# A change to a kernel

A Trainium2 kernel in raw Bass. Each change is traced through the code before it is run; then its result is given, and at the end why.

## The inputs

From the reference program:

~~~python
D_MODEL = 1024
BATCH = 1
SEQ = 1024
DEPTH = 1
CHUNK = 64
QBLK = 128
N_MEM = 256
HEAD_DIM = 64
FOX_HEADS = 8
FOX_W = FOX_HEADS * HEAD_DIM
SWA_HEADS = 8
SWA_KV_HEADS = 2
SWA_Q_W = SWA_HEADS * HEAD_DIM
SWA_KV_W = SWA_KV_HEADS * HEAD_DIM
WINDOW = 128
WINDOW_CHUNKS = WINDOW // CHUNK
MEM_HEADS = 4
MEM_HEAD_DIM = 128
MEM_W = MEM_HEADS * MEM_HEAD_DIM
N_BRANCH = 3
ROPE_THETA = 10000.0
D_FF = ((8 * D_MODEL + 3 * 256 - 1) // (3 * 256)) * 256
EPS = 1e-6
IN_SPLITS = (FOX_W, FOX_W, FOX_W, FOX_HEADS, SWA_Q_W, SWA_KV_W, SWA_KV_W, MEM_W, N_BRANCH * D_MODEL)
D_IN = sum(IN_SPLITS)
kernel_name = 'hybrid_fox_swa_memxattn_gated_block'
_drawn_inputs = setup_inputs
def setup_inputs(seed: int = 0) -> dict:
    key = jax.random.key(seed)
    ks = jax.random.split(key, 20)
    f32 = jnp.float32
    def nrm(k, shape, fan_in):
        return jax.random.normal(k, shape, f32) * (fan_in ** -0.5)
    def gain(k, dim):
        return 1.0 + 0.05 * jax.random.normal(k, (DEPTH, dim), f32)
    return {
        'x': jax.random.normal(ks[0], (BATCH, SEQ, D_MODEL), f32),
        'mem': jax.random.normal(ks[1], (BATCH, N_MEM, D_MODEL), f32),
        'g_mix_pre': gain(ks[2], D_MODEL),
        'g_mix_post': gain(ks[3], D_MODEL),
        'w_in': nrm(ks[4], (DEPTH, D_MODEL, D_IN), D_MODEL),
        'b_fgate': 3.0 + 0.5 * jax.random.normal(ks[5], (DEPTH, FOX_HEADS), f32),
        'b_branch': 0.02 * jax.random.normal(ks[6], (DEPTH, N_BRANCH * D_MODEL), f32),
        'sinks': 0.5 * jax.random.normal(ks[7], (DEPTH, SWA_HEADS), f32),
        'g_mem': gain(ks[8], D_MODEL),
        'w_mem_kv': nrm(ks[9], (DEPTH, D_MODEL, 2 * MEM_W), D_MODEL),
        'w_o_fox': nrm(ks[10], (DEPTH, FOX_W, D_MODEL), FOX_W),
        'w_o_swa': nrm(ks[11], (DEPTH, SWA_Q_W, D_MODEL), SWA_Q_W),
        'w_o_mem': nrm(ks[12], (DEPTH, MEM_W, D_MODEL), MEM_W),
        'w_out': nrm(ks[13], (DEPTH, D_MODEL, D_MODEL), D_MODEL),
        'g_ffn_pre': gain(ks[14], D_MODEL),
        'g_ffn_post': gain(ks[15], D_MODEL),
        'w_ffn_in': nrm(ks[16], (DEPTH, D_MODEL, 2 * D_FF), D_MODEL),
        'w_ffn_out': nrm(ks[17], (DEPTH, D_FF, D_MODEL), D_FF),
    }
def setup_inputs(seed=0):
    import zlib
    import numpy as np
    out = dict(_drawn_inputs(seed))
    spreads = {}
    factors = {'b_branch': 8.0, 'sinks': 64.0, 'g_mem': 2.951}
    for name, (base, spread) in spreads.items():
        noise = np.random.default_rng([zlib.crc32(name.encode()), seed]).standard_normal(out[name].shape)
        drawn = base * np.exp(spread * noise) if base else spread * noise
        out[name] = __import__('jax').numpy.asarray(drawn.astype(out[name].dtype))
    for name, factor in factors.items():
        out[name] = (out[name] * factor).astype(out[name].dtype)
    return out
~~~

## The kernel

This version passes the check below. Parts that the changes do not touch are left out, as marked.

~~~python
from contextlib import ExitStack
import numpy as np
import concourse.bass as bass
from concourse import mybir
F32, F32R, BF16 = mybir.dt.float32, mybir.dt.float32r, mybir.dt.bfloat16
ALU, ACT, AX = mybir.AluOpType, mybir.ActivationFunctionType, mybir.AxisListType
P = 128
D = 1024
S = 1024
KD = D // P
NT = S // P
HALF = 512
# ... lines 13 to 19 left out
FOX, SWA, MEM = 0, 1, 2
# ... lines 21 to 24 left out
    def sb(self, name, shape, dtype=F32, side=None):
        return self.stack.enter_context(self.nc.sbuf_tensor(name, shape, dtype, side=side))
    def ps(self, name, shape, dtype=F32):
        return self.stack.enter_context(self.nc.psum_tensor(name, shape, dtype))
    def sem(self, name):
        made = self.nc.alloc_semaphore(name)
        Kit.sems.append(made)
        return made
# ... lines 33 to 37 left out
def f32(ap):
    return ap.bitcast(F32)
# ... lines 40 to 52 left out
class Projection:
    def __init__(self, kit, T, name, nb, turns, col, before=None):
        self.T, self.nb, self.turns, self.col, self.before = T, nb, turns, col, before
# ... lines 56 to 73 left out
    def split_high(self, act, turn, b):
# ... lines 75 to 79 left out
        act.activation(W.view(W.hi, b), W.view(W.raw, b), ACT.Copy).then_inc(W.hi_ready, 1)
    def split_low(self, dve, turn, b):
        W = self.W
        dve.wait_ge(W.hi_ready, turn * self.nb + b + 1)
        dve.tensor_tensor(W.view(W.lo, b), W.view(W.raw, b), f32(W.view(W.hi, b)),
                          ALU.subtract).then_inc(W.lo_ready, 1)
    def project(self, pe, turn, first, last):
        W, T = self.W, self.T
        if isinstance(turn, int) and turn == 0 and first == 0 < last and self.before:
            had = self.before
            if had.before:
                pe.wait_ge(had.kept, had.turns * 2 * had.nb + 2)
        for n in range(first, last):
            b, half, k = n // (2 * KD), (n // KD) % 2, n % KD
            if n % (2 * KD) == 0:
                pe.wait_ge(W.lo_ready, turn * self.nb + b + 1)
            if k == 0:
                pe.wait_ge(self.kept, turn * (2 * self.nb) + 2 * b + half + 1)
# ... lines 98 to 102 left out
    def keep(self, act, turn, n):
        act.wait_ge(self.done, turn * (2 * self.nb) + n + 1)
        act.activation(self.T.raw[:, n // 2, HALF * (n % 2):HALF * (n % 2 + 1)], self.T.proj_ps[:, n % 2, :],
                       ACT.Copy).then_inc(self.kept, 1)
    def swap_halves(self, sp, turn, b):
        raw, rot = self.T.raw, self.T.rot
        sp.wait_ge(self.kept, (turn * self.nb + b) * 2 + 2 + 2)
        for q in range(4):
            sp.dma_start(rot[32 * q:32 * q + 32, b, :], raw[32 * (q ^ 1):32 * (q ^ 1) + 32, b, :])\
                .then_inc(self.rot_loaded[b], 16)
    def rope(self, pool, turn, b):
        raw, rot = self.T.raw[:, b, :], self.T.rot[:, b, :]
        pool.wait_ge(self.rot_loaded[b], 64 * (turn + 1))
        pool.tensor_tensor(raw, raw, self.T.rope[:, 0, :], ALU.mult).then_inc(self.roped, 1)
        pool.tensor_tensor(rot, rot, self.T.rope[:, 1, :], ALU.mult).then_inc(self.roped, 1)
        pool.wait_ge(self.roped, (turn * self.nb + b) * 3 + 2)
        pool.tensor_tensor(raw, raw, rot, ALU.add).then_inc(self.roped, 1)
def normalise_stage(nc, T):
    with ExitStack() as stack:
        kit = Kit(nc, stack)
# ... lines 123 to 129 stand in the diff
        turned_ps = kit.ps("turned_ps", [P, 4, HALF])
        kv_ps = kit.ps("kv_ps", [P, 2, HALF])
        loaded = [kit.sem(f"nat_loaded{i}") for i in range(4)]
# ... lines 133 to 139 left out
        W = Weights(kit, "wkv", 3, D, T.w_raw, T.w_hi, T.w_lo)
# ... lines 141 to 148 left out
        def _(sp):
# ... lines 150 to 154 left out
            for t, (src, *_) in enumerate(tiles):
# ... lines 156 to 158 left out
                if t == 0:
                    sp.dma_start(gains[:, 0, :], T.d["g_mem"][0:1, :].to_broadcast([P, D])).then_inc(g_loaded, 16)
                    sp.dma_start(T.ident[:], T.d["ident"]).then_inc(consts_loaded, 16)
                if t == 1:
                    sp.dma_start(gains[:, 1, :], T.d["g_mix_pre"][0:1, :].to_broadcast([P, D])).then_inc(g_loaded, 16)
# ... lines 164 to 167 left out
        def _(act):
# ... lines 169 to 174 left out
            def split_w(n):
# ... lines 176 to 178 left out
                act.activation(W.view(W.hi, n % 3), W.view(W.raw, n % 3), ACT.Copy).then_inc(W.hi_ready, 1)
            def keep_kv(n):
                act.wait_ge(kv_done, n + 1)
                act.activation(T.mem_kv[:, n, :], kv_ps[:, n % 2, 0:N_MEM], ACT.Copy).then_inc(kv_kept, 1)
            square(0)
            square(1)
            for t, (_, _, hi, _, at) in enumerate(tiles):
# ... lines 186 to 189 left out
                for b in range(2):
                    act.wait_ge(turned, 2 * t + b + 1)
                    act.activation(hi[:, 4 * b:4 * b + 4, P * at:P * (at + 1)],
                                   turned_ps[:, (2 * t + b) % 4, :].rearrange("p (c n) -> p c n", c=4),
                                   ACT.Copy).then_inc(hi_done, 1)
# ... lines 195 to 207 left out
        def _(dve):
# ... lines 209 to 217 left out
            for t, (_, _, hi, lo, at) in enumerate(tiles):
                if t < n_kv:
                    dve.wait_ge(W.hi_ready, t + 1)
                    dve.tensor_tensor(W.view(W.lo, t % 3), W.view(W.raw, t % 3), f32(W.view(W.hi, t % 3)),
                                      ALU.subtract).then_inc(W.lo_ready, 1)
                if t + 1 < n_tiles:
                    scale(t + 1)
                for b in range(2):
                    dve.wait_ge(hi_done, 2 * t + b + 1)
                    cut = (slice(None), slice(4 * b, 4 * b + 4), slice(P * at, P * (at + 1)))
                    dve.tensor_tensor(lo[cut],
                                      turned_ps[:, (2 * t + b) % 4, :].rearrange("p (c n) -> p c n", c=4),
                                      f32(hi[cut]), ALU.subtract).then_inc(lo_done, 1)
# ... lines 231 to 262 left out
def shared_stage(nc, T):
    with ExitStack() as stack:
        kit = Kit(nc, stack)
        blocks = [COL["flog"], COL["sk"], COL["sv"]]
        nb = len(blocks)
        mine = Projection(kit, T, "sh", nb, 1, lambda turn, b: blocks[b])
        W, done = mine.W, mine.done
        mq = T.projection[MEM] = Projection(kit, T, "mem", 2, 2, lambda turn, b: COL["mq"] + (2 * turn + b) * P, mine)
        ps = kit.ps("shared_ps", [P, 2, 2, HALF])
        turn_ps = kit.ps("shared_turn_ps", [P, 2, HALF])
        nh = 8
        z, az, ez, sp_, lf, ones, cum, cum8 = (kit.sb(n, [nh, S]) for n in (
# ... lines 275 to 281 stand in the diff
        kept = kit.sem("shared_kept")
        rot_loaded, roped = kit.sem("shared_rot_loaded"), kit.sem("shared_roped")
        mem_hi_done, mem_done = kit.sem("mem_hi_done"), kit.sem("mem_split_done")
# ... lines 285 to 288 left out
        def _(sp):
            for n in range(nb):
# ... lines 291 to 297 left out
            for q in range(4):
                sp.dma_start(rot[32 * q:32 * q + 32, :], raw[32 * (q ^ 1):32 * (q ^ 1) + 32, 0, :])\
# ... lines 300 to 306 left out
        def _(act):
# ... lines 308 to 310 left out
            act.activation(T.mk_hi[:], T.mem_kv[:, 0:4, :], ACT.Copy).then_inc(mem_hi_done, 1)
            for b in range(2):
                act.wait_ge(turned, b + 1)
                act.activation(T.mv_hi[:, 2 * b:2 * b + 2, :, :],
                               turn_ps[:, b, :].rearrange("p (h t d) -> p h t d", h=2, t=2),
                               ACT.Copy).then_inc(mem_hi_done, 1)
# ... lines 317 to 326 left out
            for n in range(2):
                for h in range(2):
                    act.wait_ge(done, 2 * (n + 1) + h + 1)
                    act.activation(raw[:, n, HALF * h:HALF * (h + 1)], ps[:, 1 - n, h, :],
                                   ACT.Copy).then_inc(kept, 1)
# ... lines 332 to 334 left out
            for kv in range(2):
                for half in range(2):
                    act.activation(T.k1[64 * half:64 * half + 64, kv, :], raw[64 * kv:64 * kv + 64, 0, :],
                                   ACT.Copy).then_inc(k_hi, 1)
            for b in range(2):
                act.wait_ge(turned, 2 + b + 1)
                act.activation(T.v[:, :, 4 * b:4 * b + 4, 0, :],
                               turn_ps[:, b, :].rearrange("p (t h d) -> p h t d", t=4, h=2),
                               ACT.Copy).then_inc(v_hi, 1)
# ... lines 344 to 346 left out
        def _(dve):
# ... lines 348 to 351 left out
            dve.tensor_tensor(T.mk_lo[:], T.mem_kv[:, 0:4, :], f32(T.mk_hi[:]), ALU.subtract).then_inc(mem_done, 1)
            for b in range(2):
                dve.wait_ge(mem_hi_done, b + 2)
                dve.tensor_tensor(T.mv_lo[:, 2 * b:2 * b + 2, :, :],
                                  turn_ps[:, b, :].rearrange("p (h t d) -> p h t d", h=2, t=2),
                                  f32(T.mv_hi[:, 2 * b:2 * b + 2, :, :]), ALU.subtract).then_inc(mem_done, 1)
            dve.wait_ge(small_loaded, 48)
            dve.tensor_scalar(T.sink_raw[:], T.sink[:], 1.0 / T.scale[SWA], None, ALU.mult).then_inc(mem_done, 1)
            dve.wait_ge(gate_act, 4)
            dve.scalar_tensor_tensor(out=lf[:], in0=z[:], scalar=0.0, in1=sp_[:],
                                     op0=ALU.min, op1=ALU.subtract).then_inc(gate_dve, 1)
# ... lines 363 to 365 left out
            dve.tensor_scalar(cum8[:], cum[:], -1.0 / T.scale[FOX], None, ALU.mult).then_inc(gate_dve, 2)
# ... lines 367 to 370 left out
            dve.tensor_tensor(rot[:], rot[:], T.rope[:, 1, :], ALU.mult).then_inc(roped, 1)
            dve.wait_ge(roped, 2)
            dve.tensor_tensor(raw[:, 0, :], raw[:, 0, :], rot[:], ALU.add).then_inc(roped, 1)
            for kv in range(2):
                dve.wait_ge(k_hi, 2 * kv + 2)
                rows = slice(64 * kv, 64 * kv + 64)
                for half in range(2):
                    dve.tensor_tensor(T.k2[64 * half:64 * half + 64, kv, :], raw[rows, 0, :],
                                      f32(T.k1[rows, kv, :]), ALU.subtract).then_inc(k_done, 1)
            for b in range(2):
                dve.wait_ge(v_hi, b + 1)
                dve.tensor_tensor(T.v[:, :, 4 * b:4 * b + 4, 1, :],
                                  turn_ps[:, b, :].rearrange("p (t h d) -> p h t d", t=4, h=2),
                                  f32(T.v[:, :, 4 * b:4 * b + 4, 0, :]), ALU.subtract).then_inc(v_done, 1)
        @block.tensor
        def _(pe):
# ... lines 387 to 393 left out
            for n in range(nb):
# ... lines 395 to 407 left out
            for b in range(2):
                for t in range(4):
                    at = P * (4 * b + t)
# ... lines 411 to 417 stand in the diff
    turns = {FOX: 4, SWA: 2, MEM: 2}[branch]
    nb = {FOX: 3, SWA: 2, MEM: 2}[branch]
    heads = {FOX: 2, SWA: 4, MEM: 2}[branch]
    chunks = {FOX: 1, SWA: 2, MEM: 2}[branch]
    units = [(a, g) for a in range(heads) for g in range(NT // 2)]
    NU = len(units)
    NQ = 2 * NU
    def keys(i):
        return {FOX: (0, i + 1), SWA: (max(i - 1, 0), i + 1), MEM: (0, 2)}[branch]
# ... lines 427 to 449 left out
    maxima_of = [len(x) if branch == FOX or w[0] != w[1] else 1 for x, w in zip(pieces, widths)]
    first_bank = [sum(banks_of[:n]) for n in range(NU + 1)]
    first_max = [sum(maxima_of[:n]) for n in range(NU + 1)]
    NB, NM = first_bank[NU], first_max[NU]
    RS = 3
    STEPS = NU + 4
    PROBS = 3
    bank = lambda it, n: (n if branch == FOX else it * NB + n) % RS
    unit_of_chunk = NU // chunks
    places, start_groups = 2 * (NU + 2), START[branch]
    def plan(n_blocks):
        left = n_blocks * 2 * KD - start_groups
        fill_at = [start_groups + (left * p) // places for p in range(places + 1)]
        split_before = {b: max(0, next(t for t in range(STEPS) if fill_at[2 * t + 2] > 2 * KD * b) - 2)
                        for b in range(n_blocks)}
        return fill_at, split_before
# ... lines 466 to 473 stand in the diff
        kept, raw, roped = own.kept, T.raw, own.roped
        coming = None
        if branch == MEM:
            coming = T.projection[SWA] = Projection(kit, T, "swa", 2, 2,
                                                    lambda turn, b: COL["sq"] + (2 * turn + b) * P, own)
        if branch == SWA:
            coming = T.projection[FOX] = Projection(
                kit, T, "fox", 3, 4, lambda turn, b: turn * P + (COL["fq"], COL["fk"], COL["fv"])[b], own)
        prob = kit.sb(name + "_prob", [P, PROBS, 2, S if branch == FOX else 2 * P])
# ... lines 483 to 489 stand in the diff
        top = kit.sb(name + "_top", [P, 2, 2, 2])
        top2 = kit.sb(name + "_top2", [P, 2, 2])
        if branch == MEM:
            q_hi, q_lo = (kit.sb("mem_" + n, [P, heads, S], F32R) for n in ("q_hi", "q_lo"))
            k_hi, k_lo, v_hi, v_lo = T.mk_hi, T.mk_lo, T.mv_hi, T.mv_lo
        else:
            q_both = kit.sb(name + "_q", [P, heads, S], F32R)
        if branch == SWA:
            k1, k2, v = T.k1, T.k2, T.v
        if branch == FOX:
            k1 = kit.sb("fox_k1", [P, 2, S], F32R)
            k2 = kit.sb("fox_k2", [P, S], F32R)
            v = kit.sb("fox_v", [P, 2, NT, 2, HD], F32R)
            cum_b = kit.sb("fox_cum", [P, 2, S])
        score_ps = kit.ps(name + "_score_ps", [P, RS, HALF])
        turn_ps = kit.ps(name + "_turn_ps", [P, 2, HALF])
        out_ps = kit.ps(name + "_out_ps", [P, HALF])
        act_unpacked = kit.sem(name + "_act_unpacked")
        dve_unpacked = kit.sem(name + "_dve_unpacked")
        v_turned = kit.sem(name + "_v_turned")
        scored = kit.sem(name + "_scored")
        maxed = kit.sem(name + "_maxed")
        topped = kit.sem(name + "_topped")
        negated = kit.sem(name + "_negated")
        exped = kit.sem(name + "_exped")
# ... lines 515 to 520 left out
        pt_lo_done = kit.sem(name + "_pt_lo_done")
        pv_done = kit.sem(name + "_pv_done")
        lower_kept = kit.sem(name + "_lower_kept")
        out_done = kit.sem(name + "_out_done")
        stored = [kit.sem(f"{name}_stored{c}") for c in range(chunks)]
        cum_loaded = [kit.sem(f"{name}_cum_loaded{a}") for a in range(2)]
        waited = kit.sem(name + "_waited")
        ACT_U = {FOX: 6, SWA: 4, MEM: 2}[branch]
        DVE_U = {FOX: 8, SWA: 4, MEM: 2}[branch]
        ACT_EARLY, DVE_EARLY = {FOX: (2, 3), SWA: (2, 2), MEM: (1, 1)}[branch]
        ACT_LATE, DVE_LATE = 2 * ACT_EARLY, 2 * DVE_EARLY
        out_dram = T.out_dram[branch]
        block = stack.enter_context(nc.Block())
        def over_turns(engine, body):
            if turns > 2:
                with engine.Fori(0, turns - 1) as it:
                    body(it, own, it + 1)
            else:
                for it in range(turns - 1):
                    body(it, own, it + 1)
            body(turns - 1, coming, 0)
        @block.sync
        def _(sp):
            for c in range(chunks):
                sp.sem_inc(stored[c], 1)
            def load_cum(turn, a, wait):
                sp.wait_ge(maxed, wait)
                sp.dma_start(cum_b[:, a, :], T.cum_dram[bass.ds(turn * 2 + a, 1), :].to_broadcast([P, S]))\
                    .then_inc(cum_loaded[a], 16)
            def body(it, nxt, turn, later, later_turn):
                if branch == FOX:
                    load_cum(it, 1, it * NM + RS)
                if branch == SWA:
                    own.swap_halves(sp, it, 1)
                for b in range(later.nb if later else 0):
                    later.load(sp, later_turn, b)
                    if b == 1 and nxt.rot_loaded:
                        nxt.swap_halves(sp, turn, 0)
                if branch == FOX and nxt:
                    load_cum(turn, 0, it * NM + first_max[NU // 2] + RS)
                for c in range(chunks):
                    sp.wait_ge(out_done, it * NU + (c + 1) * unit_of_chunk + 1)
                    sp.dma_start(out_dram[bass.ds(P * (it * chunks + c), P), :], out_sb[:, c, :])\
                        .then_inc(stored[c], 16)
            if branch == FOX:
                load_cum(0, 0, RS)
            if turns > 2:
                with sp.Fori(0, turns - 2) as it:
# ... lines 569 to 576 stand in the diff
                act.sem_inc(coming.kept, 2)
            act.sem_inc(exped, 2 * RS)
            def unpack(it, c):
                if c == 1:
                    act.wait_ge(scored, it * NB + 1)
                rows, swapped = slice(64 * c, 64 * c + 64), slice(64 - 64 * c, P - 64 * c)
                if branch == FOX:
                    act.wait_ge(kept, it * 2 * nb + 4 + 2)
                    act.activation(q_both[rows, c, :], raw[rows, 0, :], ACT.Copy).then_inc(act_unpacked, 1)
                    act.activation(k1[swapped, c, :], raw[rows, 1, :], ACT.Copy).then_inc(act_unpacked, 1)
                if branch == SWA:
                    act.wait_ge(roped, (it * nb + c + 1) * 3)
                    for h in range(2):
                        act.activation(q_both[64 * h:64 * h + 64, 2 * c + h, :], raw[64 * h:64 * h + 64, c, :],
                                       ACT.Copy).then_inc(act_unpacked, 1)
                if branch == MEM:
                    act.wait_ge(kept, (it * nb + c) * 2 + 2 + 2)
                    act.activation(q_hi[:, c, :], raw[:, c, :], ACT.Copy).then_inc(act_unpacked, 1)
            def unpack_values(it):
                act.wait_ge(pv_done, it * NU + 1)
                for b in range(2):
                    act.wait_ge(v_turned, it * 2 + b + 1)
                    act.activation(v[:, :, 4 * b:4 * b + 4, 0, :],
                                   turn_ps[:, b, :].rearrange("p (t h d) -> p h t d", t=4, h=2),
                                   ACT.Copy).then_inc(act_unpacked, 1)
            def exp(it, u):
                act.wait_ge(negated, it * NU + u + 1)
                for q in range(2):
                    i = 2 * units[u][1] + q
                    nk = P * (keys(i)[1] - keys(i)[0])
                    p = prob[:, u % PROBS, q, 0:nk]
                    n, c = bank(it, first_bank[u]), 2 * P * q
                    act.activation(p, p if branch == FOX else score_ps[:, n, c:c + nk], ACT.Exp,
                                   bias=neg[:, u % 2, q:q + 1], scale=scale,
                                   accum_out=den[:, u % 2, q:q + 1]).then_inc(exped, 1)
                if branch == SWA:
                    head = heads * it + units[u][0]
                    act.activation(esink[:, u % 2, :], neg[:, u % 2, :], ACT.Exp,
                                   bias=T.sink[:, head:head + 1]).then_inc(sunk, 1)
            def split_hi(it, u):
                for s, pack in enumerate(packs[u]):
                    n, w = first_pack[u] + s, width_of(pack)
                    act.wait_ge(turned, it * NS + n + 1)
                    act.activation(pt_hi[:, u % 2, s, 0:w], turn_ps[:, n % 2, 0:w], ACT.Copy).then_inc(pt_hi_done, 1)
            def keep_lower(it, u):
                if branch != MEM:
                    act.wait_ge(pv_done, it * NU + u + 2)
                    act.activation(tmp[:, u % 2, :], out_ps[64:P, 0:2 * P], ACT.Copy).then_inc(lower_kept, 1)
            def body(it, nxt, turn):
                fill_at, split_before = plan(nxt.nb) if nxt else (None, None)
                kept_halves = 0
# ... lines 628 to 639 stand in the diff
                            if kept_halves == 2:
                                act.wait_ge(dve_unpacked, it * DVE_U + DVE_LATE)
                            nxt.keep(act, turn, kept_halves)
# ... lines 643 to 654 stand in the diff
        def _(dve):
            dve.sem_inc(maxed, RS)
            dve.sem_inc(pt_lo_done, 2)
            dve.sem_inc(out_done, 1)
            def low(out, whole, high):
                dve.tensor_tensor(out, whole, f32(high), ALU.subtract).then_inc(dve_unpacked, 1)
            def unpack(it, c):
                rows, swapped = slice(64 * c, 64 * c + 64), slice(64 - 64 * c, P - 64 * c)
                if c == 1:
                    dve.wait_ge(scored, it * NB + 1)
                if branch == FOX:
                    n = it * DVE_U + DVE_EARLY * c
                    dve.wait_ge(kept, it * 2 * nb + 4 + 2)
                    dve.tensor_copy(k1[rows, c, :], raw[rows, 1, :]).then_inc(dve_unpacked, 1)
                    dve.wait_ge(act_unpacked, it * ACT_U + 2 * c + 1)
                    low(q_both[swapped, c, :], raw[rows, 0, :], q_both[rows, c, :])
                    dve.wait_ge(dve_unpacked, n + 1)
                    low(k2[rows, :], raw[rows, 1, :], k1[rows, c, :])
                if branch == SWA:
                    for h in range(2):
                        mine, other = slice(64 * h, 64 * h + 64), slice(64 - 64 * h, P - 64 * h)
                        dve.wait_ge(act_unpacked, it * ACT_U + 2 * c + h + 1)
                        low(q_both[other, 2 * c + h, :], raw[mine, c, :], q_both[mine, 2 * c + h, :])
                if branch == MEM:
                    dve.wait_ge(act_unpacked, it * ACT_U + c + 1)
                    low(q_lo[:, c, :], raw[:, c, :], q_hi[:, c, :])
            def unpack_values(it):
                for b in range(2):
                    dve.wait_ge(act_unpacked, it * ACT_U + ACT_LATE + b + 1)
                    low(v[:, :, 4 * b:4 * b + 4, 1, :],
                        turn_ps[:, b, :].rearrange("p (t h d) -> p h t d", t=4, h=2),
                        v[:, :, 4 * b:4 * b + 4, 0, :])
            def maxima(it, u):
                a, g = units[u]
                tops = top[:, u % 2, :, 0]
                if branch == FOX:
                    if g == 0:
                        dve.wait_ge(cum_loaded[a], 16 * it + 16)
# ... lines 693 to 720 left out
            def normalise(it, u):
                dve.wait_ge(exped, it * NQ + 2 * u + 2 + 2 * RS)
                total = den
                if branch == SWA:
                    dve.wait_ge(sunk, it * NU + u + 1)
                    dve.tensor_tensor(den2[:, u % 2, :], den[:, u % 2, :], esink[:, u % 2, :],
                                      ALU.add).then_inc(summed, 1)
                    dve.wait_ge(summed, it * NU + u + 1)
                    total = den2
                dve.reciprocal(inv[:, u % 2, :], total[:, u % 2, :]).then_inc(inverted, 1)
                dve.wait_ge(inverted, it * NU + u + 1)
# ... lines 732 to 736 left out
            def split_lo(it, u):
                for s, pack in enumerate(packs[u]):
                    n, w = first_pack[u] + s, width_of(pack)
                    dve.wait_ge(pt_hi_done, it * NS + n + 1)
                    dve.tensor_tensor(pt_lo[:, u % 2, s, 0:w], turn_ps[:, n % 2, 0:w], f32(pt_hi[:, u % 2, s, 0:w]),
                                      ALU.subtract).then_inc(pt_lo_done, 1)
            def keep_out(it, u):
                a, g = units[u]
                at = slice(2 * P * g, 2 * P * (g + 1))
# ... lines 746 to 751 stand in the diff
                else:
                    dve.wait_ge(lower_kept, it * NU + u + 1)
                    rows = slice(64 * (a % 2), 64 * (a % 2) + 64)
                    dve.tensor_tensor(out_sb[rows, chunk, at], out_ps[0:64, 0:2 * P], tmp[:, u % 2, :],
                                      ALU.add).then_inc(out_done, 1)
            def body(it, nxt, turn):
                split_before = plan(nxt.nb)[1] if nxt else None
# ... lines 759 to 781 stand in the diff
            if branch == SWA:
                own.rope(pool, 0, 1)
                own.rope(pool, 1, 0)
                own.rope(pool, 1, 1)
            if branch == MEM:
                coming.rope(pool, 0, 0)
        @block.tensor
        def _(pe):
            pe.sem_inc(scored, 1)
            pe.sem_inc(pv_done, 1)
            def turn_values(it):
                pe.wait_ge(kept, (it + 1) * 2 * nb + 2)
                pe.wait_ge(pt_lo_done, it * NS + 2)
                for b in range(2):
                    for t in range(4):
                        mm = pe.transpose(turn_ps[:, b, P * t:P * (t + 1)],
                                          raw[:, 2, P * (4 * b + t):P * (4 * b + t + 1)], T.ident[:])
                    mm.then_inc(v_turned, 1)
            def scores(it, u):
                a, g = units[u]
                if u == 0:
                    pe.wait_ge(act_unpacked, it * ACT_U + ACT_EARLY)
                    pe.wait_ge(dve_unpacked, it * DVE_U + DVE_EARLY)
                if u == NU // 2:
                    pe.wait_ge(act_unpacked, it * ACT_U + ACT_LATE)
                    pe.wait_ge(dve_unpacked, it * DVE_U + DVE_LATE)
                if branch != FOX:
                    pe.wait_ge(exped, it * NQ + 2 * u + 2)
                for q, c, w, b, to in pieces[u]:
                    k0 = keys(2 * g + q)[0]
                    cut = slice(P * (2 * g + q), P * (2 * g + q + 1))
                    at = slice(P * k0 + c, P * k0 + c + w)
                    n = first_bank[u] + b
                    if branch == FOX:
# ... lines 816 to 819 left out
                    if branch == MEM:
# ... lines 821 to 823 left out
                    else:
                        rows = slice(64 * (a % 2), 64 * (a % 2) + 64)
                        kk1, kk2 = (k1[:, a, at], k2[rows, at]) if branch == FOX else \
# ... lines 827 to 834 left out
                    if branch == FOX or q == 1:
                        mm.then_inc(scored, 1)
            def transposes(it, u):
                g = units[u][1]
                pe.wait_ge(normed, it * NQ + 2 * u + 2)
                for s, pack in enumerate(packs[u]):
                    n = first_pack[u] + s
                    pe.wait_ge(pt_lo_done, it * NS + n + 1)
                    for j, a, b, to in pack:
                        for q in range(a // P, b // P):
                            at = P * (j - keys(2 * g + q)[0])
                            c = to + P * q - a
                            mm = pe.transpose(turn_ps[:, n % 2, c:c + P], prob[:, u % PROBS, q, at:at + P],
                                              T.ident[:])
                    mm.then_inc(turned, 1)
            def outputs(it, u):
                head = units[u][0]
                if u == 0 and branch == FOX:
                    pe.wait_ge(dve_unpacked, it * DVE_U + DVE_U)
                pe.wait_ge(out_done, it * NU + u + 1)
                pe.wait_ge(pt_lo_done, it * NS + first_pack[u + 1] + 2)
                parts = [(s, *part) for s, pack in enumerate(packs[u]) for part in pack]
                for s, j, a, b, to in parts:
                    first, last = (s, j, a, b, to) == parts[0], (s, j, a, b, to) == parts[-1]
                    out, hi, lo = out_ps[:, a:b], pt_hi[:, u % 2, s, to:to + b - a], pt_lo[:, u % 2, s, to:to + b - a]
                    if branch == MEM:
                        mm = product(pe, out, v_hi[:, heads * it + head, j, :], v_lo[:, heads * it + head, j, :],
                                     hi, lo, start=first, stop=last)
                    else:
                        vv = v[:, head if branch == FOX else it, j, :, :].rearrange("p a d -> p (a d)")
# ... lines 865 to 867 left out
            def body(it, nxt, turn):
                fill_at = plan(nxt.nb)[0] if nxt else None
                scores(it, 0)
                if branch == FOX:
                    turn_values(it)
                if nxt:
                    nxt.project(pe, turn, 0, start_groups)
                for t in range(STEPS - 1):
                    if 2 <= t < NU + 2:
                        transposes(it, t - 2)
                    if nxt and t < NU + 2:
                        nxt.project(pe, turn, fill_at[2 * t], fill_at[2 * t + 1])
                    if t >= 3:
                        outputs(it, t - 3)
                    if nxt and t < NU + 2:
                        nxt.project(pe, turn, fill_at[2 * t + 1], fill_at[2 * t + 2])
# ... lines 884 to 889 stand in the diff
        NJ = KD
        KO = 4
        width = (KD + KO) * P
        W = Weights(kit, "wmg", 2, width, T.w_raw, T.w_hi, T.w_lo)
        o_hi, o_lo = (kit.sb(n, [P, 2, KO, S], F32R) for n in ("branch_hi", "branch_lo"))
        o_raw = kit.sb("branch_raw", [P, S])
# ... lines 896 to 912 left out
        def _(sp):
            def load(b, j, s, n):
                if n is not None:
                    sp.wait_ge(W.lo_ready, n - 1)
                sp.dma_start(W.view(W.raw, s, 0, KD * P).rearrange("p (k n) -> p k n", k=KD),
                             w_in[:, :, bass.ds(j * P + (COL["glog"] + b * D), P)]).then_inc(W.loaded[s], 16)
# ... lines 919 to 940 left out
        def _(act):
            def split_w(s, n):
                act.wait_ge(W.loaded[s], n * 16 + (32 - 16 * s))
                act.activation(W.view(W.hi, s), W.view(W.raw, s), ACT.Copy).then_inc(W.hi_ready, 1)
# ... lines 945 to 955 left out
            def split_branch(b, it):
                act.wait_ge(raw_loaded, it * 16 + ((b - 1) * KO * 16 + 16))
                act.sem_inc(waited, 1)
                act.activation(o_hi[:, b % 2, bass.ds(it, 1), :].rearrange("p a s -> p (a s)"), o_raw[:],
                               ACT.Copy).then_inc(o_hi_done, 1)
# ... lines 961 to 967 left out
            for c in range(KO):
                act.activation(o_hi[:, 0, c, :], T.merged[:, c, :], ACT.Copy).then_inc(o_hi_done, 1)
# ... lines 970 to 975 left out
        def _(dve):
            dve.sem_inc(weighted, 2)
            def split_w(s, n):
                dve.wait_ge(W.hi_ready, n + 1)
                dve.tensor_tensor(W.view(W.lo, s), W.view(W.raw, s), f32(W.view(W.hi, s)),
                                  ALU.subtract).then_inc(W.lo_ready, 1)
# ... lines 982 to 996 left out
            def split_branch(b, it):
                dve.wait_ge(o_hi_done, it + (b * KO + 1))
                cut = bass.ds(it, 1)
                dve.tensor_tensor(o_lo[:, b % 2, cut, :].rearrange("p a s -> p (a s)"), o_raw[:],
                                  f32(o_hi[:, b % 2, cut, :]).rearrange("p a s -> p (a s)"),
                                  ALU.subtract).then_inc(o_lo_done, 1)
# ... lines 1003 to 1008 left out
            for c in range(KO):
                dve.wait_ge(o_hi_done, c + 1)
                dve.tensor_tensor(o_lo[:, 0, c, :], T.merged[:, c, :], f32(o_hi[:, 0, c, :]),
                                  ALU.subtract).then_inc(o_lo_done, 1)
# ... lines 1013 to 1042 left out
def output_stage(nc, T):
    with ExitStack() as stack:
        kit = Kit(nc, stack)
# ... lines 1046 to 1050 left out
        turn_ps = kit.ps("out_turn_ps", [P, 2, HALF])
        gains = kit.sb("out_gains", [P, 2, D])
# ... lines 1053 to 1091 left out
        def _(sp):
            for n, (_, j) in enumerate(slots):
# ... lines 1094 to 1097 left out
                if n == 2:
                    for i, name in enumerate(("g_mix_post", "g_ffn_pre")):
                        sp.dma_start(gains[:, i, :], T.d[name][0:1, :].to_broadcast([P, D])).then_inc(g_loaded, 16)
# ... lines 1101 to 1104 left out
        def _(act):
            def split_w(n):
# ... lines 1107 to 1109 left out
                act.activation(W.view(W.hi, n % 3), W.view(W.raw, n % 3), ACT.Copy).then_inc(W.hi_ready, 1)
# ... lines 1111 to 1124 left out
            def split_h(t):
                for b in range(2):
                    act.wait_ge(turned, 2 * t + b + 1)
                    act.activation(T.h2_hi[:, 4 * b:4 * b + 4, P * t:P * (t + 1)],
                                   turn_ps[:, b, :].rearrange("p (c n) -> p c n", c=4),
                                   ACT.Copy).then_inc(h_hi_done, 1)
            for j in range(KD):
                act.activation(m_hi[:, j, :], T.merged[:, j, :], ACT.Copy).then_inc(m_hi_done, 1)
# ... lines 1133 to 1159 left out
        def _(dve):
            def split_w(n):
                dve.wait_ge(W.hi_ready, n + 1)
                dve.tensor_tensor(W.view(W.lo, n % 3), W.view(W.raw, n % 3), f32(W.view(W.hi, n % 3)),
                                  ALU.subtract).then_inc(W.lo_ready, 1)
# ... lines 1165 to 1179 left out
            def renormalise(t):
                dve.wait_ge(rooted_x1, t + 1)
                dve.scalar_tensor_tensor(out=normed[:, t % 2, :], in0=x1[:, t, :], scalar=stat[:, t, 4:5],
                                         in1=gains[:, 1, :], op0=ALU.mult, op1=ALU.mult).then_inc(renormed, 1)
            def split_h(t):
                for b in range(2):
                    dve.wait_ge(h_hi_done, 2 * t + b + 1)
                    cut = (slice(None), slice(4 * b, 4 * b + 4), slice(P * t, P * (t + 1)))
                    dve.tensor_tensor(T.h2_lo[cut], turn_ps[:, b, :].rearrange("p (c n) -> p c n", c=4),
                                      f32(T.h2_hi[cut]), ALU.subtract).then_inc(h_lo_done, 1)
            for j in range(KD):
                dve.wait_ge(m_hi_done, j + 1)
                dve.tensor_tensor(m_lo[:, j, :], T.merged[:, j, :], f32(m_hi[:, j, :]),
                                  ALU.subtract).then_inc(m_lo_done, 1)
# ... lines 1194 to 1227 left out
def ffn_stage(nc, T):
    with ExitStack() as stack:
        kit = Kit(nc, stack)
# ... lines 1231 to 1253 left out
        stored = [kit.sem("out_stored0"), kit.sem("out_stored1")]
# ... lines 1255 to 1260 left out
        def _(sp):
# ... lines 1262 to 1273 left out
            sp.dma_start(gain[:], T.d["g_ffn_post"][0:1, :].to_broadcast([P, D])).then_inc(g_loaded, 16)
# ... lines 1275 to 1277 left out
            for t in range(NT):
                sp.wait_ge(finished, t + 1)
                sp.dma_start(out[t], final[:, t % 2, :]).then_inc(stored[t % 2], 16)
# ... lines 1281 to 1283 left out
        def _(act):
            def split_w(g, i, sem=None, value=None):
# ... lines 1286 to 1288 left out
                act.activation(W.view(W.hi, i % 3), W.view(W.raw, i % 3), ACT.Copy).then_inc(W.hi_ready, 1)
# ... lines 1290 to 1319 left out
        def _(dve):
            dve.sem_inc(gated, 2)
            dve.sem_inc(added, 4)
            def split_w(g, i):
                dve.wait_ge(W.hi_ready, g * 6 + (i + 1))
                dve.tensor_tensor(W.view(W.lo, i % 3), W.view(W.raw, i % 3), f32(W.view(W.hi, i % 3)),
                                  ALU.subtract).then_inc(W.lo_ready, 1)
            def halves(g, i):
                for h in range(2):
# ... lines 1329 to 1334 left out
                    dve.tensor_tensor(u_lo[:, i, at], u[:, h, :], f32(u_hi[:, i, at]),
                                      ALU.subtract).then_inc(u_lo_done, 1)
# ... lines 1337 to 1361 left out
            for t in range(NT):
# ... lines 1363 to 1366 left out
                if t >= 2:
                    dve.wait_ge(stored[t % 2], 16 * (t // 2))
# ... lines 1369 to 1418 left out
def build_program(nc, drams):
    T = Shared()
    Kit.sems = []
    T.d = drams
    T.scale = {FOX: HD ** -0.5, SWA: HD ** -0.5, MEM: 128 ** -0.5}
    T.cum_dram = nc.dram_tensor("cum_scratch", (8, S), F32, kind="Internal").ap()
    T.out_dram = [nc.dram_tensor(f"branch_scratch{b}", (4 * P, S), F32, kind="Internal").ap() for b in range(3)]
    with ExitStack() as whole:
        kit = Kit(nc, whole)
        T.ident = kit.sb("ident", [P, P])
        T.minus_half = kit.sb("minus_half", [P, 1])
        T.ident_bf = kit.sb("ident_bf", [P, P], BF16)
# ... lines 1431 to 1443 stand in the diff
                T.rot = kit2.sb("rot", [P, 2, S])
                T.rope = kit2.sb("rope_sb", [P, 2, S])
                T.sink, T.sink_raw = kit2.sb("sink", [P, 8]), kit2.sb("sink_unscaled", [P, 8])
                T.k1, T.k2 = kit2.sb("swa_k1", [P, 2, S], F32R), kit2.sb("swa_k2", [P, 2, S], F32R)
                T.v = kit2.sb("swa_v", [P, 2, NT, 2, HD], F32R)
                with ExitStack() as memory:
# ... lines 1450 to 1458 left out
                    attention_stage(nc, T, MEM)
                attention_stage(nc, T, SWA)
# ... lines 1461 to 1497 left out
~~~

## The check

Each version is built for the chip and then run in the instruction-level simulator with its race detector on. The run must end, and the outputs must be finite and agree with the reference within bounds. A version can fail by a data race, a semaphore race, a deadlock, NaN or inf, wrong values, a read of memory that it has not written, or a refusal by the build. The simulator fills memory that was never written with NaN and refuses most reads of bytes that still belong to an earlier tile.

## Change 1, to the kernel above

~~~diff
--- before.py
+++ after.py
@@ -123,7 +123,7 @@
         nat = kit.sb("nat", [P, 4, D])
         normed = T.rot
         junk = T.raw[:, 0, :]
-        gains = kit.sb("gains", [P, 2, D])
+        gains = T.out_sb
         ssq = kit.sb("ssq", [P, 10])
         msq = kit.sb("msq", [P, 10])
         rstd = kit.sb("rstd", [P, 10])
@@ -275,7 +275,7 @@
             "z", "abs_z", "exp_z", "softplus", "log_forget", "ones_row", "cum", "cum_scaled"))
         bias = kit.sb("forget_bias", [nh, 1])
         raw = T.rot
-        rot = kit.sb("shared_rot", [P, S])
+        rot = T.out_sb[:, 0, :]
         small_loaded = kit.sem("small_loaded")
         gate_act, gate_dve = kit.sem("gate_act"), kit.sem("gate_dve")
         cum_stored = kit.sem("cum_stored")
@@ -411,7 +411,7 @@
                     mm = pe.transpose(turn_ps[:, b, P * t:P * (t + 1)], raw[:, 1, at:at + P], T.ident[:])
                 mm.then_inc(turned, 1)
             mq.project(pe, 0, KD // 2, mq.groups)
-START = {FOX: 8, SWA: 2, MEM: 2}
+START = {FOX: 5, SWA: 2, MEM: 2}
 def attention_stage(nc, T, branch):
     name = ("fox", "swa", "mem")[branch]
     scale = T.scale[branch]
@@ -466,8 +466,8 @@
     def halves_by(fill_at, t):
         return fill_at[min(2 * t, places)] // KD
     step_with = lambda n: next(t for t in range(STEPS) if halves_by(plan(nb)[0], t) >= n)
-    early_at = {FOX: step_with(4), SWA: max(step_with(2) + 3, NU // 2), MEM: max(step_with(2), NU // 2)}[branch]
-    late_at = {FOX: 0, SWA: 5, MEM: 1}[branch]
+    early_at = {FOX: step_with(4), SWA: max(step_with(2) + 5, NU // 2), MEM: max(step_with(2), NU // 2)}[branch]
+    late_at = {FOX: 1, SWA: 6, MEM: 1}[branch]
     with ExitStack() as stack:
         kit = Kit(nc, stack)
         own = T.projection[branch]
@@ -483,7 +483,7 @@
         n_packs = max(len(x) for x in packs)
         pt_hi = kit.sb(name + "_pt_hi", [P, 2, n_packs, HALF], F32R)
         pt_lo = kit.sb(name + "_pt_lo", [P, 2, n_packs, HALF], F32R)
-        out_sb = kit.sb(name + "_out", [P, chunks, S])
+        out_sb = T.out_sb
         tmp = kit.sb(name + "_tmp", [64, 2, 2 * P]) if branch != MEM else None
         neg, den, den2, inv, esink = (kit.sb(f"{name}_{n}", [P, 2, 2]) for n in
                                       ("neg", "den", "den2", "inv", "esink"))
@@ -569,8 +569,9 @@
                     body(it, own, it + 1, own, it + 2)
             body(turns - 2, own, turns - 1, coming, 0)
             body(turns - 1, coming, 0, coming, 1)
-            for c in range(chunks):
-                sp.wait_ge(stored[c], 16 * turns + 1)
+            if branch == FOX:
+                for store in [(stored[0], 16 * turns + 1), *T.stores]:
+                    sp.wait_ge(*store)
         @block.scalar
         def _(act):
             if coming:
@@ -628,12 +629,19 @@
                 for t in range(STEPS):
                     if t >= 4:
                         keep_lower(it, t - 4)
-                    if t == late_at:
-                        unpack(it, 1)
                     if nxt:
                         for b in range(nxt.nb):
                             if split_before[b] == t:
                                 nxt.split_high(act, turn, b)
+                    if 2 <= t < NU + 2:
+                        split_hi(it, t - 2)
+                    if t < NU:
+                        exp(it, t)
+                    if branch == FOX and t == 0:
+                        unpack_values(it)
+                    if t == late_at:
+                        unpack(it, 1)
+                    if nxt:
                         while kept_halves < halves_by(fill_at, t):
                             if kept_halves == 0:
                                 act.wait_ge(dve_unpacked, it * DVE_U + (DVE_LATE if branch == FOX else DVE_EARLY))
@@ -643,12 +651,6 @@
                             kept_halves += 1
                         if t == early_at and nxt == own:
                             unpack(turn, 0)
-                    if 2 <= t < NU + 2:
-                        split_hi(it, t - 2)
-                    if t < NU:
-                        exp(it, t)
-                    if branch == FOX and t == 0:
-                        unpack_values(it)
             unpack(0, 0)
             over_turns(act, body)
         @block.vector
@@ -746,6 +748,8 @@
                 chunk = u // unit_of_chunk
                 if u % unit_of_chunk == 0:
                     dve.wait_ge(stored[chunk], 16 * it + 1)
+                    if isinstance(it, int) and it == 0 and T.stores:
+                        dve.wait_ge(*T.stores[chunk])
                 if branch == MEM:
                     dve.wait_ge(pv_done, it * NU + u + 2)
                     dve.tensor_copy(out_sb[:, chunk, at], out_ps[:, 0:2 * P]).then_inc(out_done, 1)
@@ -759,23 +763,26 @@
                 for t in range(STEPS):
                     if t >= 4:
                         keep_out(it, t - 4)
-                    if t == late_at:
-                        unpack(it, 1)
+                    if nxt and t == 0:
+                        nxt.split_low(dve, turn, 0)
                     if t < NU:
                         maxima(it, t)
-                    if nxt:
-                        for b in range(nxt.nb):
-                            if split_before[b] == t:
-                                nxt.split_low(dve, turn, b)
-                        if t == early_at and nxt == own:
-                            unpack(turn, 0)
+                    for b in range(1, nxt.nb if nxt else 0):
+                        if split_before[b] == t:
+                            nxt.split_low(dve, turn, b)
                     if 2 <= t < NU + 2:
                         split_lo(it, t - 2)
                     if branch == FOX and t == 0:
                         unpack_values(it)
                     if 1 <= t <= NU:
                         normalise(it, t - 1)
+                    if t == late_at:
+                        unpack(it, 1)
+                    if t == early_at and nxt == own:
+                        unpack(turn, 0)
             unpack(0, 0)
+            if branch == FOX:
+                dve.wait_ge(*T.stores[0])
             over_turns(dve, body)
         @block.gpsimd
         def _(pool):
@@ -884,6 +891,7 @@
                     if t + 1 < NU:
                         scores(it, t + 1)
             over_turns(pe, body)
+    T.stores = [(sem, 16 * turns + 1) for sem in stored] + (T.stores if branch == SWA else [])
 def merge_stage(nc, T):
     with ExitStack() as stack:
         kit = Kit(nc, stack)
@@ -1431,13 +1439,14 @@
         T.masks_bf = kit.sb("masks_bf", [P, 3 * P], BF16)
         T.w_raw = kit.sb("w_raw", [P, 3 * D])
         T.w_hi, T.w_lo = kit.sb("w_hi", [P, 3 * D], F32R), kit.sb("w_lo", [P, 3 * D], F32R)
-        T.projection = {}
+        T.projection, T.stores = {}, []
         with ExitStack() as first:
             kit1 = Kit(nc, first)
             T.h_hi, T.h_lo = (kit1.sb(n, [P, KD, S], F32R) for n in ("h_hi", "h_lo"))
             projected = first.enter_context(ExitStack())
             kit5 = Kit(nc, projected)
             T.raw = kit5.sb("raw", [P, 3, S])
+            T.out_sb = kit5.sb("branch_out", [P, 2, S])
             T.proj_ps = kit5.ps("proj_ps", [P, 2, HALF])
             with ExitStack() as early:
                 kit2 = Kit(nc, early)
~~~

### Trace

1. The diff, in order.
 - `gains = T.out_sb` in normalise: [P,2,D] now aliases [P,2,S] with S = D = 1024.
 - `rot = T.out_sb[:, 0, :]` in the shared stage replaces a private [P,S] buffer.
 - `START[FOX]` goes 8 to 5, which moves `fill_at`.
 - `early_at[SWA]` goes +3 to +5; `late_at` is FOX 0 to 1, SWA 5 to 6.
 - `out_sb = T.out_sb` is shared by all three branches.
 - The end wait on `stored` is now only in FOX, over `T.stores`.
 - ScalarE body: `split_hi`, `exp`, `unpack_values` move before `unpack(it,1)` and the keeps.
 - VectorE `keep_out` gains a wait on `T.stores[chunk]`.
 - VectorE body: `split_low` for block 0 at t = 0 before maxima; the unpacks move to the end of the step; FOX waits `T.stores[0]` up front.
 - `T.stores` is assigned after each stage; `T.out_sb` is allocated in `kit5`; `T.stores` starts empty.

2. Buffer life. `kit5` encloses `raw` and, by the printed indentation, normalise, shared, MEM, SWA and FOX, since `T.raw` is used by all. `out_sb` in FOX used chunks = 1 and indexes `chunk` 0. Space: MEM and SWA lose 8 KiB each and gain 8, FOX loses 4 KiB and gains 8, normalise loses 8 and gains 8, shared loses 4 and gains 8. Growth is at most 4 KiB; the total cannot be formed.

3. normalise to shared: could shared's `rot` DMA land while VectorE still reads `gains`? The writes wait on `kept` of projected blocks, which need the hi/lo of all x tiles, made from the normalised tiles after the gain multiplication. Each stage also opens its own `nc.Block`. The gains reads precede by data dependence and by VectorE's order.

4. shared to MEM: the last use of `rot` is `raw[:, 0, :] + rot` on VectorE. MEM's first write of `out_sb` is `keep_out` on VectorE at t = 4, after `dve.wait_ge(pv_done, u + 2)`. Intervening VectorE operations wait on `act_unpacked` and others, and shared's own `k_hi` follows the completed `roped` add through ScalarE. The chain is semaphore-borne. This closes on the `k_hi` path, since ScalarE's k1 copy reads the sum.

5. `T.stores` values. MEM: chunks = 2? `chunks = {FOX: 1, SWA: 2, MEM: 2}`; `sem_inc(stored[c], 1)`, then 16 per turn: final 16*2+1 = 33. After MEM, `T.stores` = two pairs (sem, 33), plus [] as branch is not SWA. In SWA, `T.stores[chunk]` for chunk 0, 1 are MEM's pairs. The SWA wait occurs at it == 0, u % unit_of_chunk == 0: each chunk once. NU for SWA is 4*4 = 16, unit_of_chunk 8; MEM 2*4 = 8, unit 4. After SWA: its two pairs first, then MEM's two. In FOX, chunk 0 waits `T.stores[0]` = SWA chunk 0; `it` is a Fori register, hence the wait in front. FOX writes only chunk 0. The final SP wait covers stored[0] at 16*4+1 = 65, SWA's two and MEM's two. Were semaphores alive across stages? `alloc_semaphore` has no scope exit shown.

6. FOX's front wait: `dve.wait_ge(*T.stores[0])` sits after `unpack(0, 0)`. SWA's stores are issued by SP in order and SP had no wait on FOX's VectorE before them: SP's last SWA body store needs `out_done` of the last SWA unit, already issued by VectorE. No cycle.

 With the end wait gone, SP may enter FOX with SWA stores in flight. Reads of `out_sb` chunk 1 by SWA's store remain while FOX writes chunk 0 only. No overlap.

7. START for FOX = 5. NU = 2*4 = 8, places = 20, left = 3*16 - 5 = 43. `fill_at[p] = 5 + 43p//20`: p=0: 5, 2: 9, 4: 13, 6: 17, 8: 22, 10: 26, 12: 30, 14: 35, 16: 39, 18: 43, 20: 48. `halves_by(t)` = fill_at[2t]//8: t=0: 0, 1: 1, 2: 1, 3: 2, 4: 2, 5: 3, 6: 3, 7: 4, 8: 4, 9: 5, 10: 6. `early_at` = 7. STEPS = 12, so all six halves are kept by t = 10. split_before: b=0: first t with fill_at[2t+2] > 0 is 0, giving 0; b=1: > 16 is t=2 (17), giving 0; b=2: > 32 is t=6 (35), giving 4.

8. Deadlock question at FOX t = 0. PE order: `scores(0)`, `turn_values`, `project(0..5)`, then in the loop t=0 `project(5..7)`, `project(7..9)`, `scores(1)`. The project needs `lo_ready` of block 0: VectorE's `split_low(0)` at t=0 now precedes `maxima(0)`. It waits `hi_ready`, from ScalarE `split_high(0)` at t=0, which comes ahead of `exp(0)`. ScalarE's split_high waits on the load; fine. `split_high(1)` at t=0 likewise precedes `exp(0)`. Its left-out lines may wait on PE's release of a slot; with three slots and nb=3 the old reader is the previous turn's block. The old order also had it before `exp`.

 ScalarE then does `exp(0)` needing `negated` from VectorE maxima(0), which needs `scored` and, by `turn_values`, nothing more. Then `unpack_values(it)` waits `pv_done >= it*NU+1` and `v_turned`; PE delivers after `scores(0)`. VectorE `unpack_values` needs ScalarE's copies. No cycle.

9. FOX `unpack(it,1)` now at t=1 after `exp(1)`. It waits `scored >= it*NB+1`. `scores(NU//2 = 4)` needs `act_unpacked >= ACT_LATE = 4`. FOX count order on ScalarE per turn: ACT_U = 6 with unpack(0) 2, unpack(1) 2, values 2. `unpack_values` at t=0 now comes before `unpack(1)` at t=1. So the counter after t=0 is 2 + 2 values = 4, and `act_unpacked >= 4` would be met by values rather than by unpack c=1. Was that so before? Old late_at 0 put `unpack(it,1)` ahead of `unpack_values` in t=0, giving early 2, late 4, values 6. The constants assumed that order.

10. Follow it on VectorE. `unpack_values` waits `act_unpacked >= it*6 + ACT_LATE + b + 1` = 5 and 6. On turn 0, ScalarE at t=0 raises it to 4 with the values; 5 and 6 need `unpack(0,1)`, at ScalarE t=1 after `split_hi` (none) and `exp(1)`. `exp(it,1)` waits `negated >= 2`, from VectorE `maxima(1)` at VectorE t=1. VectorE at t=0 is still inside `unpack_values`, as `if branch == FOX and t == 0: unpack_values(it)` comes before t=1. So VectorE waits for 5, ScalarE waits for `negated >= 2`.

 Is `negated` for u=1 produced elsewhere? `maxima` is called only in the loop at t; the body of `maxima` is left out in part (693 to 720), but `negated` for unit 1 depends on unit 1's maxima, and `normalise(it, 0)` is also at t=1. Nothing on another engine is printed that could raise `act_unpacked`. ScalarE is in order: `unpack(0,1)` cannot pass the waiting `exp(0,1)`.

11. Check for an escape: does `exp` wait at t=1 with `negated, 0*8+1+1 = 2`? Yes, `u + 1`. Could `sem_inc` seed `negated` or `act_unpacked`? The printed seeds are `exped` by 2*RS, `coming.kept`, `maxed`, `pt_lo_done`, `out_done`, `scored`, `pv_done`. Lines between may seed others, but `negated` seeded would break `exp` at u = 0. The code passed earlier with `act_unpacked` starting at 0, as its ACT_U arithmetic shows. ScalarE sequence is 1, 2 (unpack(0,0)), 3, 4 (values), then the block. VectorE needs 5: a cycle on every schedule. The Trainium skill's TensorE page calls ScalarE and VectorE strict FIFO, so neither queue steps over its wait.

12. Remaining places briefly. SWA `late_at` 6: NU//2 = 8, `scores(8)` is called at PE t=7, so `unpack(1)` at t=6 is in time; SWA has no values unpack. MEM at 1: `scores(4)` at t=3, in time. These do not change the finding; both stages finish before FOX starts.

13. Forecast: in FOX's first turn VectorE stops in `unpack_values` for `act_unpacked` 5, while ScalarE stops in `exp(0,1)` for `negated` 2, which only VectorE's next step gives. This is certain on every schedule. The miscounted waits could also let stale operands through, but VectorE's wait needs the larger number and stops first. The buffer sharing itself closes through `T.stores`. The run is expected to hang.

Verdict before the run: it deadlocks (chance of passing: 4 in 100).

### Result

The version deadlocked.

~~~text
DeadlockException: Deadlock detected!
simulate(): machine quiescent with 16 timeline(s) still parked — deadlock:
  Core 0: DVE waits for ACT, ACT waits for DVE.
  The program has branches, so an instruction said to be still to come may never run.
  Core 0: DVE is stuck at I-4377 (TensorTensor, kernel.py:662): fox_act_unpacked (Sem214) is 4 and must be >= 5. ACT I-4035 (Activation, kernel.py:600) adds 1 on each pass of its loop, and ACT is stuck in that loop at I-4043; 9 more instructions would add to it.
  Core 0: ACT is stuck at I-4043 (Activation, kernel.py:610): fox_negated (Sem220) is 1 and must be >= 2. DVE I
~~~

## Trying a fix

Steps 9 to 11 found it: DVE's `fox_act_unpacked` 4 of 5 is the first values wait, ACT's `fox_negated` 1 of 2 is `exp(0, 1)`. The moved order needs counts early, values, late; `ACT_LATE`, `DVE_LATE` and `unpack`'s offsets still encode early, late, values.

~~~diff
--- before.py
+++ after.py
@@ -529,5 +529,5 @@
         DVE_U = {FOX: 8, SWA: 4, MEM: 2}[branch]
         ACT_EARLY, DVE_EARLY = {FOX: (2, 3), SWA: (2, 2), MEM: (1, 1)}[branch]
-        ACT_LATE, DVE_LATE = 2 * ACT_EARLY, 2 * DVE_EARLY
+        ACT_LATE, DVE_LATE = ACT_U, DVE_U
         out_dram = T.out_dram[branch]
         block = stack.enter_context(nc.Block())
@@ -666,8 +666,8 @@
                     dve.wait_ge(scored, it * NB + 1)
                 if branch == FOX:
-                    n = it * DVE_U + DVE_EARLY * c
+                    n = it * DVE_U + (DVE_LATE - DVE_EARLY) * c
                     dve.wait_ge(kept, it * 2 * nb + 4 + 2)
                     dve.tensor_copy(k1[rows, c, :], raw[rows, 1, :]).then_inc(dve_unpacked, 1)
-                    dve.wait_ge(act_unpacked, it * ACT_U + 2 * c + 1)
+                    dve.wait_ge(act_unpacked, it * ACT_U + (ACT_LATE - ACT_EARLY) * c + 1)
                     low(q_both[swapped, c, :], raw[rows, 0, :], q_both[rows, c, :])
                     dve.wait_ge(dve_unpacked, n + 1)
@@ -683,5 +683,5 @@
             def unpack_values(it):
                 for b in range(2):
-                    dve.wait_ge(act_unpacked, it * ACT_U + ACT_LATE + b + 1)
+                    dve.wait_ge(act_unpacked, it * ACT_U + ACT_EARLY + b + 1)
                     low(v[:, :, 4 * b:4 * b + 4, 1, :],
                         turn_ps[:, b, :].rearrange("p (t h d) -> p h t d", t=4, h=2),
~~~

Values now wait for 3 and 4, which ScalarE reaches at step 0. The late unpack waits for 5 and 6; scores and keeps wait for 6 and 8. SWA and MEM keep 4, 4 and 2, 2. The first keep waits for VectorE's step 1, which needs only `scores(1)` and `exp(0)`, so no new cycle appears. A left-out use of the old counts, or a hidden fault in the shared buffer, remains the risk. Chance of passing: 86 in 100.

The patched version passed the check.

The pass bears out the recounted offsets for FOX; the patched version was not run on a chip. No run tested the four changed lines singly. The patch cures the fault: each wait that it changes counts up to its own group, and the late unpack stays at step 1. `outputs` at unit 0 still waits for all 8 of `dve_unpacked`, which takes in the late unpack as well as the values. The try's "needs only `scores(1)` and `exp(0)`" is false: VectorE's `unpack(it, 1)` also waits for ScalarE's, which stands before the keep. The groups still share counters, so another move needs another recount.

## Why change 1 failed

The rule comes from the code: a threshold on a shared counter covers a group of increments only in an issue order that puts the whole group within that count. In the passing kernel, `late_at` 0 put `unpack(it, 1)` ahead of the values. A chip would likely hang too (not run): the Trainium skill's TensorE page makes ScalarE and VectorE strict FIFO, and its hang page lists unsatisfiable waits.

The trace in hindsight. The trace's forecast was right; steps 9 and 10 decided it.

Step 8 is false in "needs ScalarE's copies. No cycle", and steps 9 to 11 overturn it. Step 8 is also false in "nothing more": in FOX, `maxima` at `g == 0` also waits for `cum_loaded[a]`, which is not part of the cycle. Step 11's "The printed seeds are" leaves out `sp.sem_inc(stored[c], 1)`, which does not affect the cycle. Step 12's "both stages finish before FOX starts" is too strong: by step 6, SWA's stores may still be in flight then.

Step 13's doubt about stale operands is real in the failing code at ScalarE's first `keep`: it waits for `dve_unpacked` 6, which 3 from `unpack(0, 0)`, 2 value subtractions and the first copy of `unpack(0, 1)` would reach before VectorE has read `raw` for the q remainder. `scores` at unit 4 is covered, since `outputs` for unit 0 stands before it on PE and waits for `dve_unpacked` 8. VectorE's wait for `n + 1` in `unpack(0, 1)` is 4 there, which the first value subtraction meets before the `k1` copy that the wait was written for. No run shows the early `keep`; in the patched version `DVE_LATE` is 8 in FOX, so that `keep` waits for the whole late unpack.

Steps 3, 4, 8 and 10 rest partly on left-out lines. The run reached FOX, so MEM and SWA did not block it.

To carry over. When a change moves one of several groups of increments that share a semaphore, recount every wait on that semaphore in the new issue order, and check whether the increment it now needs stands behind a wait on the waiting engine's own later work.
